# A change to a kernel

A Trainium2 kernel in raw Bass. Each change is traced through the code before it is run; then its result is given, and at the end why.

## The inputs

From the reference program:

~~~python
D_MODEL = 1024
BATCH = 1
SEQ = 256
DEPTH = 2
CTX_LEN = 256
GRID_W = 64
MIX_WIDTH = D_MODEL
A_WIDTH = MIX_WIDTH // 2
A_GROUPS = 4
A_GROUP_CH = A_WIDTH // A_GROUPS
A_CHUNK = 128
NA_HEADS = 8
NA_HEAD_DIM = (MIX_WIDTH - A_WIDTH) // NA_HEADS
NA_WIDTH = NA_HEADS * NA_HEAD_DIM
NA_WIN_ROWS = 8
NA_WIN_COLS = 16
O_NA_Q = 2 * A_WIDTH
O_NA_K = O_NA_Q + NA_WIDTH
O_NA_V = O_NA_K + NA_WIDTH
AB_IN_WIDTH = O_NA_V + NA_WIDTH
FN_WIDTH = MIX_WIDTH // 2
FN_GROUPS = 4
FN_GROUP_CH = FN_WIDTH // FN_GROUPS
GLA_HEADS = 4
GLA_VAL_WIDTH = MIX_WIDTH - FN_WIDTH
GLA_KEY_WIDTH = GLA_VAL_WIDTH // 2
GLA_DK = GLA_KEY_WIDTH // GLA_HEADS
GLA_DV = GLA_VAL_WIDTH // GLA_HEADS
GLA_LOW_RANK = 16
GLA_GATE_TEMP = 16.0
GLA_CHUNK = 64
O_Q = FN_WIDTH
O_K = O_Q + GLA_KEY_WIDTH
O_V = O_K + GLA_KEY_WIDTH
O_G = O_V + GLA_VAL_WIDTH
O_A = O_G + GLA_VAL_WIDTH
CD_IN_WIDTH = O_A + 2 * GLA_LOW_RANK
FFN_HIDDEN = -(-8 * D_MODEL // (3 * 256)) * 256
ROPE_BASE = 10000.0
RMS_EPS = 1e-6
def setup_inputs(seed=0):
    out = dict(first_inputs(seed))
    for name, value in second_inputs(seed + 1).items():
        if name != "x":
            out[name + "_2"] = value
    return out
def setup_inputs(seed=0):
    import zlib
    import numpy as np
    out = dict(_drawn_inputs(seed))
    spreads = {}
    factors = {'ab_sgu_norm_w': 4.17,
     'ab_sgu_b': 4.471,
     'ab_rel_bias': 4.228,
     'cd_decay_b_fwd': 5.575,
     'cd_decay_b_bwd': 6.329,
     'cd_head_norm_w': 4.107,
     'ev_ckv_gain_2': 6.802,
     'ev_sinks_2': 52.553,
     'od_pe_k_2': 37.632,
     'od_pe_v_2': 4.453}
    for name, (base, spread) in spreads.items():
        noise = np.random.default_rng([zlib.crc32(name.encode()), seed]).standard_normal(out[name].shape)
        drawn = base * np.exp(spread * noise) if base else spread * noise
        out[name] = jnp.asarray(drawn.astype(out[name].dtype))
    for name, factor in factors.items():
        out[name] = (out[name] * factor).astype(out[name].dtype)
    return out
~~~

## The kernel

This version passes the check below. Parts that the changes do not touch are left out, as marked.

~~~python
from contextlib import ExitStack
import itertools
import math
import numpy as np
import concourse.bass as bass
from concourse import mybir
F32 = mybir.dt.float32
U32 = mybir.dt.uint32
F32R = mybir.dt.float32r
ALU = mybir.AluOpType
ACT = mybir.ActivationFunctionType
AX_X = mybir.AxisListType.X
P = 128
D = 1024
DC = D // P
SEQ = 256
# ... lines 17 to 19 left out
FC = FFN // P
# ... lines 21 to 26 left out
TILES = 16
SLOT = TILES * P
RING = 6
# ... lines 30 to 51 left out
SLOTS_ADA = 16 * DC // TILES
# ... lines 53 to 61 left out
SLOTS_FFN = FC * 3 * DC // TILES
SLOTS_MOE = EXPERTS * (FE // P) * 3 * DC // TILES
SLOTS_EXPERT = SLOTS_MOE // EXPERTS
FFN_AT = [SLOTS_ADA + 10 + 4]
FFN_AT.append(FFN_AT[0] + SLOTS_FFN + 8 + 4 + 4)
FFN_AT.append(FFN_AT[1] + SLOTS_FFN + 8 + 4 + 4 + 4)
HIGH_AHEAD, LOW_AHEAD = 3, 2
N_SLOTS = SLOTS_ADA + 10 + 4 + SLOTS_FFN + 8 + 4 + SLOTS_FFN + 8 + 4 + 8 + SLOTS_FFN + 7 + 4 + 4 + 8 + SLOTS_MOE
# ... lines 70 to 72 left out
    def up(self, name, n=1):
        self.count[name] = self.count.get(name, 0) + n
        v = self.count[name]
        return v + self.i * self.per[name] if self.i is not None and name in self.per else v
    def enter(self, i, per):
        self.i, self.per, self.before = i, per, dict(self.count)
# ... lines 79 to 84 left out
def build(nc, stream, ada_stream, c_rows, small, x_t, ctx_t, mem_t, ab_bias, sgu, t5_bias, band_bias, cmp_bias, out):
    with ExitStack() as ctx:
# ... lines 87 to 89 left out
        def sem(name):
            if name not in sems:
                sems[name] = ctx.enter_context(nc.semaphore(name))
            return sems[name]
        with ExitStack() as plain:
            ring, hs, arena = (plain.enter_context(nc.sbuf_tensor(name, [P, cols], F32)) for name, cols in (
                ("ring", RING * SLOT),
                ("h_normed", DC * TT),
                ("arena", ARENA)))
        ring_part, hs_part = sb("ring_part", RING * SLOT, F32R), sb("h_part", DC * TT, F32R)
# ... lines 100 to 111 left out
        hv = hs[:, :].rearrange("p (c t) -> p c t", c=DC)
        h_part = hs_part[:, :].rearrange("p (c t) -> p c t", c=DC)
# ... lines 114 to 120 left out
        def area(at, cols, pattern=None, **dims):
# ... lines 122 to 124 left out
        def part_area(at, cols, pattern=None, **dims):
            v = arena_part[:, at:at + cols]
            return v.rearrange(pattern, **dims) if pattern else v
# ... lines 128 to 151 left out
        v_att = area(8192, 2048, "p (t c) -> p t c", t=4)
        gate_tmp = area(18784, 512)
        v_junk = rstd[:, :]
        AB_BIAS = ARENA - 5120
        ab_biasv = area(AB_BIAS, 4096, "p (h q k) -> p h q k", h=8, q=2)
        sgu_w = area(AB_BIAS + 4096, 512, "p (g q) -> p g q", g=4)
        sgu_b = area(AB_BIAS + 4608, 512, "p (g q) -> p g q", g=4)
        ab_high = part_area(11264, 4096, "p (c t) -> p c t", c=DC)
        mixed_high = part_area(2048, 4096, "p (c t) -> p c t", c=DC)
        ab_slot_high = {AB_AT + n: part_area(15360 + SLOT * (n % 2), SLOT) for n in range(10)}
        out_slot_high = {AB_AT + 10 + n: part_area(at, SLOT) for n, at in enumerate((10240, 6144, 0, 6144))}
        sq_out = area(8192, DC * TT, "p (c t) -> p c t", c=DC)
        in_high = part_area(0, 4096, "p (c t) -> p c t", c=DC)
        act_buf = area(17408, 512)
        act_low = part_area(4096, 2048, "p (f t) -> p f t", f=FB)
        act_high = part_area(6144, 2048, "p (f t) -> p f t", f=FB)
        down_acc = area(8192, 4096, "p (c t) -> p c t", c=DC)
        silu_buf = [area(12288 + 512 * i, 512) for i in range(2)]
        slot_high = [part_area(13312 + SLOT * i, SLOT) for i in range(2)]
        next_high = part_area(10240, DC * SEQ, "p (c t) -> p c t", c=DC)
        cd_high = part_area(6144, DC * TT, "p (c t) -> p c t", c=DC)
        lowrank_high, lowrank_low = (part_area(12288 + 256 * i, 256, "p (c n) -> p c n", c=DC) for i in range(2))
        def next_slot_high(j, slots, at=8192):
            first = FFN_AT[j] + SLOTS_FFN
# ... lines 176 to 181 stand in the diff
            nonlocal GA
            GA += cols
            return area(GA - cols, cols, pattern, **dims)
        fT = ga(1024, "p (g t) -> p g t", g=4)
        q_ro = ga(512, "p (c t) -> p c t", c=2)
        k_ro = ga(1024, "p (c t) -> p c t", c=2)
        g_silu = ga(1024, "p (h t) -> p h t", h=4)
        v_gla = ga(2048, "p (t c) -> p t c", t=4)
        lowT = ga(512)
        z_buf = ga(2048, "p (d c t) -> p d c t", d=2, c=2)
        cum = ga(2048, "p (d c t) -> p d c t", d=2, c=2)
        soft = ga(2048, "p (d c t) -> p d c t", d=2, c=2)
        qe = ga(1024, "p (d c t) -> p d c t", d=2, c=2)
        ke = ga(1024, "p (d c t) -> p d c t", d=2, c=2)
        k_dec = soft
        kd_tok = ga(2048, "p (d c t e) -> p d c t e", d=2, c=2, t=4)
        states = ga(2048, "p (d c n e) -> p d c n e", d=2, c=2, n=4)
        running = ga(512, "p (d c e) -> p d c e", d=2, c=2)
        attT = ga(2048, "p (d h t l) -> p d h t l", d=2, h=4, t=2)
        decay = ga(32, "p (d c n) -> p d c n", d=2, c=2)
        oT = ga(1024, "p (h t) -> p h t", h=4)
        o_sq = z_buf.rearrange("p d c t -> p (d c t)")[:, 0:1024].rearrange("p (h t) -> p h t", h=4)
        dft_ab = cum.rearrange("p d c t -> p (d c t)").rearrange("p (g t e) -> p g t e", g=4, t=2)
# ... lines 205 to 231 left out
        mem_keys = [area(10272, 1024, "p (c t) -> p c t", c=4), hv[:, 0:4, SEQ:TT]]
        mem_values = [area(11296, 1024, "p (t e) -> p t e", t=2).rearrange("p t (j e) -> p t j e", j=2),
                      hv[:, 4:8, SEQ:TT].rearrange("p (t j) e -> p t j e", t=2)]
        x_tok_high = part_area(0, 2048, "p (t e) -> p t e", t=2)
        x_tok_low = part_area(2048, 2048, "p (t e) -> p t e", t=2)
        x_e_high, x_e_low = (hs_part[:, at:at + 2048].rearrange("p (c s) -> p c s", c=DC) for at in (0, 2048))
        acc_high, acc_low = part_area(4096, 1024), part_area(5120, 1024)
        e_high = [part_area(6144 + 512 * i, 512, "p (f s) -> p f s", f=FB) for i in range(2)]
        e_low = [part_area(7168 + 512 * i, 512, "p (f s) -> p f s", f=FB) for i in range(2)]
        e_silu = [area(8192 + 512 * i, 512) for i in range(2)]
        e_hid = [area(9216 + 512 * i, 512) for i in range(2)]
        pick_T = part_area(10240, 512, "p (e t) -> p e t", e=2)
        slot_gate = area(10752, 2)
        pick = part_area(11264, 512, "p (t s) -> p t s", t=2)
        moe_high = [part_area(12288 + SLOT * i, SLOT) for i in range(RING)]
# ... lines 247 to 265 left out
        def moe_slot(n):
            r = (FIRST + n) % RING
            return slice(r * SLOT, (r + 1) * SLOT), moe_high[r]
        X2 = slice(0, SEQ)
# ... lines 270 to 319 left out
            def freed(self, turn):
                return free(self._turn(turn)[0]), self._nth(turn) + 1
# ... lines 322 to 341 left out
        class Weights:
# ... lines 343 to 350 left out
            def tiles(self, n=1):
# ... lines 352 to 354 left out
                at = self.t // TILES % RING * SLOT + self.t % TILES * P
                self.t += n
                return ring[:, at:at + n * P], first
            def slots(self, n):
                at = []
                for _ in range(n):
                    self.landed()
                    at.append(self.t // TILES % RING * SLOT)
                    self.t += TILES
                return [ring[:, a:a + SLOT] for a in at]
# ... lines 365 to 371 left out
        def products(book, w, n_out, rhs, cols, kc=DC, ready=None):
            pair = []
            if ready:
# ... lines 375 to 379 left out
                for k in range(kc):
                    ready(k)
                    for n, b in enumerate(pair):
# ... lines 383 to 397 left out
        def token_products(book, w, lhs, tiles, n=2, cols=512):
            parts = w.slots(n)
            per = SLOT // cols
# ... lines 401 to 410 left out
        def keep_busy(book, n, cols=SEQ):
# ... lines 412 to 427 left out
        def sum_pe(book, name, at, cols, chunks=DC):
# ... lines 429 to 446 left out
        def rstd_pe(book, cols, busy=0):
# ... lines 448 to 450 left out
        def root_act(book, cols, eps_at, n=D):
# ... lines 452 to 467 left out
        def squares_act(book, cols, ready, sq=None):
            sqrt_table()
            sq = sqv if sq is None else sq
            for c in range(DC):
                ready(c)
# ... lines 473 to 483 left out
        def rms_act(book, l, m, sides, ready):
            squares_act(book, SEQ * sides, ready)
# ... lines 486 to 488 left out
            for c in range(DC):
                for s in range(sides):
                    t = slice(SEQ * s, SEQ * (s + 1))
                    scaled_act(book, c == DC - 1 and s == sides - 1, last)
                    nc.scalar.activation(hv[:, c, t], hv[:, c, t], ACT.Identity, bias=shift(l, m, c, s))\
                        .then_inc(sem("h_ready"), 1)
        def rms_dve(book, l, m, sides):
            root_dve(book, SEQ * sides)
            b = spread_dve(book)
            for c in range(DC):
                for s in range(sides):
                    t = slice(SEQ * s, SEQ * (s + 1))
                    ins = nc.vector.scalar_tensor_tensor(hv[:, c, t], xv[:, c, t], scalev[:, l, m, c, s:s + 1],
                                                         PS[b][:, t], ALU.mult, ALU.mult)
                    scaled_dve(ins, c == DC - 1 and s == sides - 1, b)
        def residual_dve(book, l, m, sides, between=None):
            for c in range(DC):
# ... lines 506 to 512 left out
                if between:
                    between(c)
        def ln_pe(book, ready, at=X2):
            b = book.next_bank()
            book.eng.wait_ge(free(b), book.emptied())
            for c in range(DC):
                ready(c)
# ... lines 520 to 528 left out
        def ln_act(book, n, at=X2):
# ... lines 530 to 548 left out
        def ln_residual_dve(book, between=None):
            for c in range(DC):
                b = book.next_bank()
                book.eng.wait_ge(full(b), book.filled())
                nc.vector.scalar_tensor_tensor(xv[:, c, X2], xv[:, c, X2], ALPHA, PS[b][:, X2], ALU.mult, ALU.add)\
                    .then_inc(free(b), 1)
                if between:
                    between(c)
# ... lines 557 to 559 left out
        def low_dve(low, value, high):
            return nc.vector.tensor_tensor(low, value, high.bitcast(F32), ALU.subtract)
        def split_slot(book, n, i, used=None, per=RING, highs=None, cols=SLOT):
            if used is not None:
                book.eng.wait_ge(sem("slots_used"), used if i is None else used + i * per)
            landed = 16 * (n // RING + 1)
            book.eng.wait_ge(sem(f"slot_landed{n % RING}"), landed if i is None else landed + i * (16 * per // RING))
            at = slice(n % RING * SLOT, n % RING * SLOT + cols)
            high = (highs[n] if highs else slot_high[n % 2])[:, 0:cols]
            round_dve(book, high, ring[:, at])
            low_dve(ring_part[:, at], ring[:, at], high).then_inc(sem("slot_split"), 1)
        def slot_high_act(book, n, highs, fresh=False, used=None):
            if not fresh:
                book.eng.wait_ge(sem("slots_used"), n if used is None else used)
            book.eng.wait_ge(sem(f"slot_landed{n % RING}"), 16 * (n // RING + 1))
            nc.scalar.activation(highs[n], ring[:, n % RING * SLOT:(n % RING + 1) * SLOT], ACT.Copy)\
                .then_inc(sem("slot_rounded"), 1)
        def slot_low_dve(book, n, highs):
            at = slice(n % RING * SLOT, (n % RING + 1) * SLOT)
            book.eng.wait_ge(sem("slot_rounded"), book.up("slot_rounded"))
            low_dve(ring_part[:, at], ring[:, at], highs[n]).then_inc(sem("slot_split"), 1)
        def next_slots_act(book, j, highs):
            first = FFN_AT[j] + SLOTS_FFN
            book.eng.wait_ge(*book.freed(book.turn - DC - 1))
            slot_high_act(book, first, highs, fresh=True)
            slot_high_act(book, first + 1, highs, used=first)
        def next_low_dve(book, j, highs):
            def in_rest(f, i):
                if f == FFN_REST - 1:
                    slot_low_dve(book, FFN_AT[j] + SLOTS_FFN, highs)
            return in_rest
        def second_low_dve(book, j, highs, part):
            half_low_dve(book, FFN_AT[j] + SLOTS_FFN + 1, highs, part)
        def first_low_dve(book, j, highs, part):
            half_low_dve(book, FFN_AT[j] + SLOTS_FFN, highs, part)
        def half_low_dve(book, n, highs, part):
            cols = SLOT // 2
            if part == 0:
                book.eng.wait_ge(sem("slot_rounded"), book.up("slot_rounded"))
            at = slice(n % RING * SLOT + part * cols, n % RING * SLOT + (part + 1) * cols)
# ... lines 600 to 605 stand in the diff
            book.turn += 1
            shift_high_act(book, l, m, sides, in_high, book.freed(book.turn - 1))
        def shift_high_act(book, l, m, sides, high, last):
            for c in range(DC):
                for s in range(sides):
                    t = slice(SEQ * s, SEQ * (s + 1))
                    scaled_act(book, c == DC - 1 and s == sides - 1, last)
                    nc.scalar.activation(high[:, c, t], hv[:, c, t], ACT.Identity, bias=shift(l, m, c, s))\
                        .then_inc(sem("in_high"), 1)
        def rms_split_dve(book, l, m, sides, high=None, spread=None):
            high = in_high if high is None else high
            if spread is None:
                root_dve(book, SEQ * sides)
                spread = spread_dve(book)
            for c in range(DC + 1):
                for s in range(sides):
                    t = slice(SEQ * s, SEQ * (s + 1))
                    if c < DC:
                        ins = nc.vector.scalar_tensor_tensor(hv[:, c, t], xv[:, c, t], scalev[:, l, m, c, s:s + 1],
                                                             PS[spread][:, t], ALU.mult, ALU.mult)
                        scaled_dve(ins, c == DC - 1 and s == sides - 1, spread)
                for s in range(sides):
                    t = slice(SEQ * s, SEQ * (s + 1))
                    if c:
                        book.eng.wait_ge(sem("in_high"), book.up("in_high"))
                        ins = nc.vector.scalar_tensor_tensor(h_part[:, c - 1, t], hv[:, c - 1, t],
# ... lines 632 to 635 left out
        def ln_act_split(book, n, high=None):
# ... lines 637 to 662 left out
        def ln_dve(book, n, split=False, at=X2, high=None, gap=None):
# ... lines 664 to 678 left out
            for c in range(DC + split):
# ... lines 680 to 684 left out
                if c and split:
                    book.eng.wait_ge(sem("in_high"), book.up("in_high"))
                    nc.vector.scalar_tensor_tensor(h_part[:, c - 1, X2], xv[:, c - 1, at],
                                                   small_at("ln_b")[:, n * DC + c - 1:n * DC + c],
                                                   high[:, c - 1, X2].bitcast(F32), ALU.add, ALU.subtract)                        .then_inc(sem("in_split"), 1)
        def split_product(book, w, out_ap, high, low, start, stop, tile=None, highs=None):
# ... lines 691 to 695 left out
            w_high = (highs[n] if highs else slot_high[n % 2])[:, at:at + P]
            w_low = ring_part[:, n % RING * SLOT + at:n % RING * SLOT + at + P]
# ... lines 698 to 702 left out
        def split_products(book, w, n_out, high, low, cols, highs, ready="in_split"):
            pair = []
            for n in range(2):
                pair.append(book.next_bank())
                book.eng.wait_ge(free(pair[-1]), book.emptied())
            for k in range(DC):
                book.eng.wait_ge(sem(ready), book.up(ready))
                for n, b in enumerate(pair):
                    m = split_product(book, w, PS[b][:, 0:cols], high[:, k, 0:cols], low[:, k, 0:cols],
                                      k == 0, k == DC - 1, tile=n * DC + k, highs=highs)
                    if k == DC - 1:
                        m.then_inc(full(b), 1)
            w.t += TILES
            more_split_products(book, w, n_out - 2, high, low, cols, highs)
        def more_split_products(book, w, n_out, high, low, cols, highs):
            for n in range(n_out):
                b = book.next_bank()
                book.eng.wait_ge(free(b), book.emptied())
                for k in range(DC):
                    m = split_product(book, w, PS[b][:, 0:cols], high[:, k, 0:cols], low[:, k, 0:cols],
                                      k == 0, k == DC - 1, highs=highs)
                m.then_inc(full(b), 1)
        def split_token_products(book, w, high, low, tiles, highs, n=2, cols=512):
# ... lines 726 to 730 left out
            for k in range(DC):
# ... lines 732 to 734 left out
                w_high = highs[r][:, j * cols:(j + 1) * cols]
                w_low = ring_part[:, r % RING * SLOT + j * cols:r % RING * SLOT + (j + 1) * cols]
                for t, b in enumerate(banks):
# ... lines 738 to 747 left out
        def ffn_block_pe(book, w, low, cols, nf, first_use=False):
            pair = []
            if first_use:
# ... lines 751 to 753 left out
                for k in range(DC):
                    book.eng.wait_ge(sem("in_split"), book.up("in_split"))
                    for n, b in enumerate(pair):
# ... lines 757 to 790 left out
        def ffn_block_dve(book, cols, nf, n, i, ahead, between=None, final=None):
            todo = list(range(n + 2, n + ahead))
            for f in range(nf):
# ... lines 794 to 802 left out
                low_dve(low, act_buf[:, 0:cols], high).then_inc(sem("act_split"), 1)
                if todo:
                    split_slot(book, todo[0], i, used=todo.pop(0))
                if between:
                    between(f, i)
            for c in range(DC):
                if todo and c % 4 == 0:
                    split_slot(book, todo[0], i, used=todo.pop(0))
# ... lines 811 to 822 left out
        def ffn_pe(book, w, low, cols):
            assert w.t in [at * TILES for at in FFN_AT]
# ... lines 825 to 832 left out
        def ffn_act(book, cols, before_rest=None):
# ... lines 834 to 840 left out
        def ffn_begin_dve(book, j, cols, more=None, clear=True, at=(1, 4)):
            def between(c):
                if more:
                    more(c)
                if c in at:
                    split_slot(book, FFN_AT[j] + at.index(c), None)
                elif c == 2 and clear:
                    nc.vector.memset(down_acc[:, :, 0:cols], 0.0)
            return between
        def ffn_dve(book, j, cols, keep, final, in_loop=None, in_rest=None):
            with nc.vector.Fori(0, FFN_LOOPS) as i:
                book.enter(i, 16, {"rounded": FB + SLOTS_BLOCK})
                ffn_block_dve(book, cols, FB, FFN_AT[j], i, SLOTS_BLOCK + 2, in_loop)
# ... lines 854 to 859 left out
            ffn_block_dve(book, cols, FFN_REST, FFN_AT[j] + FFN_LOOPS * SLOTS_BLOCK, None, FFN_REST * 3 * DC // TILES,
# ... lines 861 to 881 left out
        def by_turns(lists):
            for m in range(max(map(len, lists))):
                for u, one in enumerate(lists):
                    if m < len(one):
                        yield u, m, one[m]
        def attention_pe(book, steps):
            turned, outs = {}, []
            for what, a in order(len(steps)):
                units = steps[a]["units"]
                if what == "S":
                    for unit in units:
                        b = book.fill(score_bank(unit["n"]))
                        book.eng.wait_ge(free(b), book.emptied())
                    for u, m, (to, q, k) in by_turns([unit["scores"] for unit in units]):
                        ins = nc.tensor.matmul(to, q, k, start=True, stop=True)
                        if m == len(units[u]["scores"]) - 1:
                            ins.then_inc(full(score_bank(units[u]["n"])), 1)
                elif what == "T":
                    book.eng.wait_ge(sem("probs_ready"), book.up("probs_ready"))
                    turned[a] = []
                    for unit in units:
                        b = book.fill(turned_bank(unit["n"]))
                        turned[a].append(book.turn - 1)
                        book.eng.wait_ge(free(b), book.emptied())
                        for j, e in enumerate(unit["turns"]):
                            ins = nc.tensor.transpose(PS[b][:, j * P:(j + 1) * P], e, ident)
                        ins.then_inc(full(b), 1)
                elif steps[a]["outs"]:
                    for taken in turned[a]:
                        book.eng.wait_ge(*book.freed(taken))
                    b = book.fill(out_bank(a))
                    outs.append(book.turn - 1)
                    book.eng.wait_ge(free(b), book.emptied())
                    values = [unit["values"] for unit in units]
                    for u, m, (to, v, p, first, last) in by_turns(values if steps[a]["halves"] else [sum(values, [])]):
                        ins = nc.tensor.matmul(to, v, p, start=first, stop=last)
                    for to, r in steps[a]["late"] or ():
                        ins = nc.tensor.matmul(to, r.broadcast_to([P, 64]), ident, start=True, stop=True)
                    ins.then_inc(full(b), 1)
            return outs[-2:]
        def attention_act(book, steps):
            for what, a in order(len(steps)):
                st = steps[a]
                units = st["units"]
                if what == "S":
                    book.eng.wait_ge(sem("scores_ready"), book.up("scores_ready"))
                    segs, per = st["segs"], st["n"] // len(units)
                    for u, unit in enumerate(units):
# ... lines 930 to 944 left out
                elif what == "T":
                    for u, unit in enumerate(units):
# ... lines 947 to 952 left out
                        nc.scalar.activation(dst[:, 0:cols], PS[b][:, 0:cols], ACT.Copy).then_inc(free(b), 1)
                elif st["outs"]:
                    b = book.fill(out_bank(a))
                    book.eng.wait_ge(full(b), book.filled())
                    if st["late"]:
                        for dst, out, factor in st["outs"]:
                            nc.scalar.activation(dst, factor, ACT.Copy).then_inc(sem("out_factor"), 1)
                        continue
                    for dst, src in st["outs"]:
                        ins = nc.scalar.activation(dst, src, ACT.Copy)
                    ins.then_inc(free(b), 1)
        def attention_dve(book, steps):
            turned, outs = {}, []
            def late_out():
                b, pairs = outs.pop(0)
# ... lines 968 to 999 left out
            for what, a in order(len(steps)):
                st = steps[a]
                units, segs, n = st["units"], st["segs"], st["n"]
                if what == "S":
# ... lines 1004 to 1009 left out
                    for u, unit in enumerate(units):
# ... lines 1011 to 1046 left out
                    if outs:
# ... lines 1048 to 1060 left out
                elif st["outs"]:
                    b = book.fill(out_bank(a))
                    if st["late"]:
                        outs.append((b, st["outs"]))
            while outs:
# ... lines 1066 to 1068 left out
        def step(a, units, n, seg, scale, outs, extra=0, gate=None, mask=None, sink=None, joint=False, keep=None,
# ... lines 1070 to 1072 left out
            used = whole_seg[:, :, 0:seg + 1] if sink is not None else whole_seg[:, :, 0:seg]
            return dict(units=units, n=n, segs=used, maxed=used, scale=scale, outs=outs, gate=gate, mask=mask,
# ... lines 1075 to 1086 left out
        def ab_steps():
            steps = []
            for c in range(4):
                for t in range(3):
# ... lines 1091 to 1110 left out
                    if t < 2:
                        steps.append(step(a, units, 2, TT, 64 ** -0.5,
                                          [(hv[:, 4 + c, t * P:(t + 1) * P], PS[o][:, 0:P], PS[o][:, SEQ:SEQ + P])],
                                          late=[(PS[o][half(u), SEQ:SEQ + P], late_r(a)[:, u:u + 1])
                                                for u in range(2)]))
                    else:
                        steps.append(step(a, units, 4, SEQ, 64 ** -0.5,
                                          [(hv[:, 4 + c, SEQ:TT], PS[o][:, X2], PS[o][:, SEQ:TT])],
# ... lines 1119 to 1143 left out
        def band_steps():
            steps = []
            for t, first in ((1, 0), (1, 2), (0, 0)):
# ... lines 1147 to 1161 left out
                steps.append(step(
                    a, units, 2 * heads, seg, 64 ** -0.5,
                    [(hv[:, 4 + first:4 + first + heads, t * P:(t + 1) * P], bank_at(o, heads, P))], extra=1, sink=sinks))
                steps[-1]["sink_at"] = steps[-1]["sink_at"].rearrange("p (g i) o -> p g (i o)", g=2)
            return steps
        def cross_steps(layer):
            xk, xvv = mem_keys[layer], mem_values[layer]
            steps = []
            for h in range(4):
# ... lines 1171 to 1177 left out
                steps.append(step(h, [one], 2, SEQ, 128 ** -0.5, [(hv[:, h, X2], PS[o][:, X2])], copy_dve=True))
            return steps
        def nsa_steps():
# ... lines 1181 to 1196 left out
            for t, heads in ((1, 1), (0, 2)):
                for i0 in range(0, 8, heads):
# ... lines 1199 to 1224 left out
                    steps.append(step(a, units, 4 * heads, nk, 64 ** -0.5,
                                      [(hv[:, i0:i0 + heads, t * P:(t + 1) * P], bank_at(o, heads, P))], gate=gate))
# ... lines 1227 to 1229 left out
        def _(pe):
            bk = Book(pe)
            w = Weights(bk)
            h_all = lambda k: hv[:, k, :]
            h_x = lambda k: hv[:, k, 0:SEQ]
# ... lines 1235 to 1238 left out
            def out_products(mixed, sides, outs, kc=DC):
                for taken in outs:
                    pe.wait_ge(*bk.freed(taken))
                products(bk, w, DC, lambda k: mixed(k), SEQ * sides, kc)
# ... lines 1243 to 1277 left out
            split_products(bk, w, 4, ab_high, h_part, TT, ab_slot_high)
            split_token_products(bk, w, ab_high, h_part, 4, ab_slot_high)
            more_split_products(bk, w, 8, ab_high, h_part, TT, ab_slot_high)
            split_token_products(bk, w, ab_high, h_part, 4, ab_slot_high)
# ... lines 1282 to 1292 left out
            attention_pe(bk, ab_steps())
            split_products(bk, w, DC, mixed_high, h_part, TT, out_slot_high, ready="mixed_split")
# ... lines 1295 to 1297 left out
            ffn_pe(bk, w, h_part, TT)
# ... lines 1299 to 1301 left out
            split_products(bk, w, 6, cd_high, h_part, SEQ, cd_slot_high)
            b = bk.next_bank()
            pe.wait_ge(free(b), bk.emptied())
            for k in range(DC):
                pe.wait_ge(sem("in_split"), bk.up("in_split"))
                m = split_product(bk, w, PS[b][:, :], cd_high[:, k, :], h_part[:, k, :], k == 0, k == DC - 1,
                                  highs=cd_slot_high)
            m.then_inc(full(b), 1)
            marks["cd_normed"] = bk.count["in_split"]
            more_split_products(bk, w, 1, cd_high, h_part, TT, cd_slot_high)
            more_split_products(bk, w, 4, cd_high, h_part, SEQ, cd_slot_high)
            split_token_products(bk, w, cd_high, h_part, 4, cd_slot_high)
# ... lines 1314 to 1316 left out
            for k in range(DC):
                for lhs, x in ((lowrank_high, cd_high), (lowrank_high, h_part), (lowrank_low, cd_high)):
# ... lines 1319 to 1430 left out
            out_products(h_x, 1, [])
# ... lines 1432 to 1435 left out
            ffn_pe(bk, w, h_part, SEQ)
# ... lines 1437 to 1439 left out
            split_products(bk, w, 15, next_high, h_part, SEQ, ev_slot_high)
# ... lines 1441 to 1485 left out
            outs = attention_pe(bk, dsa_steps())
            uv = small_at("w_uv", "p (h n) -> p h n", h=8)
            for taken in outs:
# ... lines 1489 to 1494 left out
            outs = attention_pe(bk, band_steps())
            out_products(h_x, 1, outs)
            def ln(ready):
                ln_pe(bk, ready)
            def last_products(c):
                pe.wait_ge(*bk.freed(bk.turn - 9 + c))
            def cross(n):
                keep_busy(bk, 1)
                products(bk, w, 4, x_x, SEQ, ready=lambda k: pe.wait_ge(sem("ln_ready"), bk.up("ln_ready")))
                for taken in bk.all_freed(bk.turn - 4, 4):
                    pe.wait_ge(*taken)
                outs = attention_pe(bk, cross_steps(n // 3))
                out_products(h_x, 1, outs, 4)
# ... lines 1508 to 1512 left out
            ffn_pe(bk, w, h_part, SEQ)
            ln(last_products)
            keep_busy(bk, 1)
            split_products(bk, w, 12, next_high, h_part, SEQ, od_slot_high)
            split_token_products(bk, w, next_high, h_part, 2, od_slot_high, n=1, cols=2 * P)
# ... lines 1518 to 1526 left out
                    m = nc.tensor.matmul(PS[b][r:r + 32, 0:P], blk[:, kv, q, :], parts[s][:, jj * P:(jj + 1) * P],
                                         start=q < 4, stop=q >= 28)
                    if jj == 0:
                        m.then_inc(sem("slots_used"), 1)
                m.then_inc(full(b), 1)
            for kv in range(2):
                pe.wait_ge(*bk.freed(bk.turn - 2))
                b = bk.next_bank()
                pe.wait_ge(free(b), bk.emptied())
                nc.tensor.matmul(PS[b][:, 0:32], quarters[kv], small_at("fold"), start=True, stop=True)\
                    .then_inc(full(b), 1)
            for taken in bk.all_freed(bk.turn - 2, 2):
                pe.wait_ge(*taken)
            b = bk.next_bank()
            pe.wait_ge(free(b), bk.emptied())
            for g in range(2):
                m = nc.tensor.matmul(PS[b][half(g), 0:15], small_at("w2_k"), hid[0][:, g, 0:15], start=True, stop=True)
            m.then_inc(full(b), 1)
            b = bk.next_bank()
            pe.wait_ge(free(b), bk.emptied())
            for j in range(4):
                for g in range(2):
                    m = nc.tensor.matmul(PS[b][32 * j:32 * j + 15, g * 64:(g + 1) * 64], hid[1][:, g, 0:15],
                                         small_at("w2_v"), start=True, stop=True)
# ... lines 1551 to 1558 stand in the diff
            pair = []
            for t in range(2):
                pair.append(bk.next_bank())
                pe.wait_ge(free(pair[-1]), bk.emptied())
            router = small_at("w_router", "p (c n) -> p c n", c=DC)
            for k in range(DC):
                pe.wait_ge(sem("ln_ready"), bk.up("ln_ready"))
                for t, b in enumerate(pair):
                    m = nc.tensor.matmul(PS[b][:, 0:EXPERTS], xv[:, k, t * P:(t + 1) * P], router[:, k, :],
                                         start=k == 0, stop=k == DC - 1)
                    if k == DC - 1:
                        m.then_inc(full(b), 1)
            for t in range(2):
                for hc in range(2):
                    b = bk.next_bank()
                    pe.wait_ge(free(b), bk.emptied())
                    for c in range(4):
                        m = nc.tensor.transpose(PS[b][:, c * P:(c + 1) * P], xv[:, 4 * hc + c, t * P:(t + 1) * P],
                                                ident)
                    m.then_inc(full(b), 1)
            pe.wait_ge(sem("chosen"), bk.up("chosen", 2))
            b = bk.next_bank()
            pe.wait_ge(free(b), bk.emptied())
            nc.tensor.matmul(PS[b][:, 0:8], small_at("earlier"), e_one[:, 0, :], start=True, stop=True)
# ... lines 1583 to 1588 left out
            def gather():
                pe.wait_ge(sem("picked"), bk.up("picked"))
                x_turns.clear()
                for n, b in enumerate(GATHER_BANKS):
# ... lines 1593 to 1624 left out
            with nc.tensor.Fori(0, times) as i:
# ... lines 1626 to 1645 left out
                def turn_hidden(f_blk, ready):
                    b = bk.fill(6 + f_blk % 2)
                    pe.wait_ge(free(b), bk.emptied())
                    pe.wait_ge(*bk.freed(ready))
# ... lines 1650 to 1675 left out
                def scatter(e, down_turn):
                    added = []
                    for cc, b in enumerate(SCATTER_BANKS):
# ... lines 1679 to 1734 left out
        def _(act):
            bk = Book(act)
            def to(dst, func=ACT.Copy, rows=slice(0, P), cols=TT, scale=1.0):
# ... lines 1738 to 1747 left out
            for j in range(2):
                m = nc.scalar.activation(ada_row[0:2, j * 512:(j + 1) * 512], PS[b][32 * j:32 * j + 2, :], ACT.Copy)
# ... lines 1750 to 1784 left out
            def mixed_high_act(c):
                nc.scalar.activation(mixed_high[:, c, :], hv[:, c, :], ACT.Copy).then_inc(sem("mixed_high"), 1)
# ... lines 1787 to 1811 left out
            def cd_high_act(s):
                t = slice(SEQ * s, SEQ * (s + 1))
                for c in range(DC):
                    scaled_act(bk, s == 1 and c == DC - 1, spread_freed)
                    nc.scalar.activation(cd_high[:, c, t], hv[:, c, t], ACT.Identity, bias=shift(1, 0, c, s))\
# ... lines 1817 to 1819 left out
            slot_high_act(bk, FFN_AT[0] + SLOTS_FFN + 2, cd_slot_high, fresh=True)
# ... lines 1821 to 1832 left out
            def mem_out(layer):
                for c in range(4):
                    to(mem_keys[layer][:, c, :], cols=SEQ)
                for t in range(2):
                    b = bk.next_bank()
                    act.wait_ge(full(b), bk.filled())
                    nc.scalar.activation(mem_values[layer][:, t, :, :], PS[b][:, :].rearrange("p (j e) -> p j e", j=2),
                                         ACT.Copy).then_inc(free(b), 1)
# ... lines 1841 to 1869 left out
            for g in range(4):
                to(hv[:, g, X2], cols=SEQ)
# ... lines 1872 to 1887 left out
            for c in range(DC):
# ... lines 1889 to 1892 left out
                nc.scalar.activation(next_high[:, c, :], xv[:, c, X2], ACT.Copy).then_inc(sem("in_high"), 1)
# ... lines 1894 to 1916 left out
            for h in range(8):
                to(hv[half(h % 2), h // 2, X2], rows=half(h % 2), cols=SEQ)
# ... lines 1919 to 1921 left out
            def split_high(n, i=None):
# ... lines 1923 to 1926 left out
                nc.scalar.activation(high, ring[:, where], ACT.Copy).then_inc(sem("moe_high"), 1)
            def cross(n):
                for c in range(4):
                    to(xq[:, c, :], cols=SEQ)
                attention_act(bk, cross_steps(n // 3))
                bk.turn += DC
                if n == 4:
                    for slot in range(HIGH_AHEAD):
                        split_high(slot)
                if n == 1:
                    return ln_act_split(bk, n)
                ln_act(bk, n)
            bk.up("in_split", 6 * DC)
            shift_stream = cross(1)
            ffn_act(bk, SEQ, shift_stream)
            next_slots_act(bk, 2, od_slot_high)
            ln_act_split(bk, 2, next_high)()
            for c in range(8):
                to(q_oT[:, c, :], cols=SEQ)
            bk.turn += 4 + 2
            to(gates[:, :, :].rearrange("p t e -> p (t e)"), ACT.Sigmoid, cols=96)
            for kv in range(2):
                to(quarters[kv], cols=P)
            for kv in range(2):
# ... lines 1951 to 1956 stand in the diff
            bk.turn += 2
            for t in range(2):
                for hc in range(2):
                    b = bk.next_bank()
                    act.wait_ge(full(b), bk.filled())
                    nc.scalar.activation(x_tok_high[:, t, hc * 512:(hc + 1) * 512], PS[b][:, :], ACT.Copy)\
                        .then_inc(sem("x_tok_high"), 1)
            def gathered():
                for n, b in enumerate(GATHER_BANKS):
                    bk.fill(b)
                    act.wait_ge(full(b), bk.filled())
                    dst = (x_e_high if n < 4 else x_e_low)[:, 2 * (n % 4):2 * (n % 4) + 2, :]
                    nc.scalar.activation(dst.rearrange("p c s -> p (c s)"), PS[b][:, :], ACT.Copy)\
                        .then_inc(free(b), 1)
            def picks_turned():
                b = bk.fill(4)
                act.wait_ge(full(b), bk.filled())
                nc.scalar.activation(pick_T.rearrange("p e t -> p (e t)"), PS[b][:, :], ACT.Copy).then_inc(free(b), 1)
                b = bk.fill(5)
                act.wait_ge(full(b), bk.filled())
                nc.scalar.activation(slot_gate, PS[b][:, 0:2], ACT.Copy).then_inc(free(b), 1)
                act.wait_ge(*bk.freed(bk.turn - 1))
            bk.turn += 1
            act.wait_ge(sem("top_gap"), bk.up("top_gap"))
# ... lines 1981 to 1983 left out
            with nc.scalar.Fori(0, times) as i:
# ... lines 1985 to 1993 left out
                def hidden_high(f_blk):
                    b = bk.fill(6 + f_blk % 2)
                    act.wait_ge(full(b), bk.filled())
                    nc.scalar.activation(e_high[f_blk % 2].rearrange("p f s -> p (f s)"), PS[b][:, :], ACT.Copy)\
                        .then_inc(sem("hid_high"), 1)
                def down_high(e, n):
                    b = bk.fill(4 + n)
                    act.wait_ge(full(b), bk.filled())
                    nc.scalar.activation(acc_high[:, n * 512:(n + 1) * 512], PS[b][:, :], ACT.Copy,
# ... lines 2003 to 2028 left out
        def _(dve):
# ... lines 2030 to 2109 left out
            for g in range(4):
# ... lines 2111 to 2117 left out
                nc.vector.tensor_tensor(hv[:, g, :], gate_tmp, uT[:, g, :], ALU.mult).then_inc(sem("sgu_ready"), 1)
# ... lines 2119 to 2121 left out
            for c in range(DC):
                dve.wait_ge(sem("mixed_high"), bk.up("mixed_high"))
                low_dve(h_part[:, c, :], hv[:, c, :], mixed_high[:, c, :]).then_inc(sem("mixed_split"), 1)
# ... lines 2125 to 2133 left out
            residual_dve(bk, 0, 0, 2, between=ffn_begin_dve(bk, 0, TT, out_chunks, clear=False, at=(4, 5)))
# ... lines 2135 to 2180 left out
            def split_cd(n):
                at = FFN_AT[0] + SLOTS_FFN + n
                split_slot(bk, at, None, used=at, highs=cd_slot_high)
# ... lines 2184 to 2188 left out
            for n in range(2 * DC + 1):
                if n < 2 * DC:
                    c, s = chunks[n]
                    t = slice(SEQ * s, SEQ * (s + 1))
                    ins = nc.vector.scalar_tensor_tensor(hv[:, c, t], xv[:, c, t], scalev[:, 1, 0, c, s:s + 1],
                                                         PS[spread][:, t], ALU.mult, ALU.mult)
                    scaled_dve(ins, n == 2 * DC - 1, spread)
                if n:
# ... lines 2197 to 2199 left out
                    nc.vector.scalar_tensor_tensor(h_part[:, c, t], hv[:, c, t], shift(1, 0, c, s),
                                                   cd_high[:, c, t].bitcast(F32), ALU.add, ALU.subtract)\
                        .then_inc(sem("in_split"), 1)
                if n == DC:
                    for k in (1, 2):
                        slot_low_dve(bk, FFN_AT[0] + SLOTS_FFN + k, cd_slot_high)
# ... lines 2206 to 2210 left out
            low_dve(lowrank_low, wl, lowrank_high).then_inc(sem("lowrank_split"), 1)
# ... lines 2212 to 2270 left out
            for d in range(2):
                for c in range(2):
                    run = running[:, d, c, :]
                    for part in range(2):
# ... lines 2275 to 2281 left out
                        for k, n in enumerate(steps[:n_steps]):
# ... lines 2283 to 2304 left out
            for hp in range(2):
                b = spread_dve(bk)
                for hh in range(2):
# ... lines 2308 to 2316 left out
                    nc.vector.tensor_tensor(hv[:, 4 + h, X2], oT[:, h, :], g_silu[:, h, :], ALU.mult)\
                        .then_inc(sem("gla_ready"), 1)
            residual_dve(bk, 1, 0, 1, between=ffn_begin_dve(bk, 1, SEQ, at=(0, 3)))
# ... lines 2320 to 2325 left out
            for c in range(DC + 1):
# ... lines 2327 to 2334 left out
                if c:
                    dve.wait_ge(sem("in_high"), bk.up("in_high"))
                    low_dve(h_part[:, c - 1, X2], xv[:, c - 1, X2], next_high[:, c - 1, :])\
                        .then_inc(sem("in_split"), 1)
            def split_ev(n, cols=SLOT):
                at = FFN_AT[1] + SLOTS_FFN + n
                split_slot(bk, at, None, used=at if n > 2 else None, highs=ev_slot_high, cols=cols)
# ... lines 2342 to 2351 left out
            split_ev(7, SLOT // 2)
# ... lines 2353 to 2393 left out
            ln_residual_dve(bk)
            ln_dve(bk, 0)
            def cross(n, between=None):
                bk.turn += 4
                attention_dve(bk, cross_steps(n // 3))
                ln_residual_dve(bk, between)
                ln_dve(bk, n, split=n == 1)
            cross(1, between=ffn_begin_dve(bk, 2, SEQ, at=(0, 3)))
# ... lines 2402 to 2410 left out
            def split_od(n):
                at = FFN_AT[2] + SLOTS_FFN + n
                split_slot(bk, at, None, used=at if n > 2 else None, highs=od_slot_high)
# ... lines 2414 to 2416 left out
            nc.vector.memset(blk[:, :, :, :], 0.0).then_inc(sem("blk_cleared"), 1)
            bk.turn += 8
            for n in range(3, 6):
                split_od(n)
            to(kcT, cols=SEQ)
            split_od(6)
            for dst in (vcT, ksT, kwT):
                to(dst, cols=SEQ)
            for kv, (src, pe_name) in enumerate(((kcT, "pe_k"), (vcT, "pe_v"))):
                dve.wait_ge(*bk.freed(bk.turn - 4 + kv))
                dve.wait_ge(sem("blk_cleared"), 1)
                for g in range(2):
                    part = src[half(g), :]
                    win = bass.AP(part.tensor, part.offset, [list(part.ap[0]), [1, 32], [16, 15]])
                    emb = small_at(pe_name)[half(g), :].rearrange("p (q z) -> p q z", z=1)
                    m = nc.vector.tensor_tensor(blk[half(g), kv, :, 16 * g:16 * g + 15], win,
                                                emb.broadcast_to([64, 32, 15]), ALU.add)
                m.then_inc(sem("windows_ready"), 1)
            for t in range(2):
                to(vs_vw[:, t, :], cols=2 * P)
            dve.wait_ge(*bk.freed(bk.turn))
            bk.turn += 1
            nc.vector.memset(score_at(2, 512), 0.0)
            for t in range(2):
# ... lines 2441 to 2446 stand in the diff
            nc.vector.tensor_copy(kcmpT[:, 0:15], PS[b][:, 0:15]).then_inc(free(b), 1)
            b = bk.next_bank()
            dve.wait_ge(full(b), bk.filled())
            for j in range(4):
                rows = slice(32 * j, 32 * j + 15)
# ... lines 2452 to 2458 stand in the diff
                where, high = moe_slot(n)
                low_dve(ring_part[:, where], ring[:, where], high).then_inc(sem("moe_split"), 1)
            def before_experts(c):
                if c in (1, 3):
                    split_low(c // 2)
                elif c == 6:
                    for table in (e_pos, e_in, e_gate):
                        nc.vector.memset(table[:, :, EXPERTS * PASSES:], 0.0)
            cross(4, between=before_experts)
            for t in range(2):
                to(logits[:, t, :], cols=EXPERTS)
            for t in range(2):
                dve.wait_ge(*bk.freed(bk.turn - 2 + t))
                nc.vector.max(top_l[:, t, :], logits[:, t, :]).then_inc(sem("dve_step"), 1)
            for t in range(2):
                dve.wait_ge(sem("dve_step"), bk.up("dve_step"))
                ins = nc.vector.max_index(whole[:, 8 * t:8 * t + 8], top_l[:, t, :], logits[:, t, :])
            ins.then_inc(sem("dve_step"), 1)
            nc.vector.tensor_tensor(stats[:, 32:34], top_l[:, :, 1], top_l[:, :, 0], ALU.subtract)\
                .then_inc(sem("top_gap"), 1)
            dve.wait_ge(sem("dve_step"), bk.up("dve_step"))
            nc.vector.tensor_copy(top_i[:, :, :].rearrange("p t e -> p (t e)"), whole[:, 0:16]).then_inc(sem("dve_step"), 1)
            dve.wait_ge(sem("dve_step"), bk.up("dve_step"))
            eid = small_at("expert_id")
# ... lines 2483 to 2543 left out
            for t in range(2):
                for n, weight in enumerate((w1, w2)):
# ... lines 2546 to 2559 left out
            with nc.vector.Fori(0, times) as i:
# ... lines 2561 to 2571 left out
                def hidden_low(f_blk):
                    b = bk.fill(6 + f_blk % 2)
                    dve.wait_ge(sem("hid_high"), bk.up("hid_high"))
                    low_dve(e_low[f_blk % 2].rearrange("p f s -> p (f s)"), PS[b][:, :],
# ... lines 2576 to 2583 left out
                def add_tokens():
                    for b in SCATTER_BANKS:
                        dve.wait_ge(free(b), bk.filled_in[b] + i * PASS_BANKS[b])
                    for cc, b in enumerate(SCATTER_BANKS):
# ... lines 2588 to 2660 left out
        def _(sp):
            def load(n, i=None, per=0, at=None):
# ... lines 2663 to 2668 left out
                sp.dma_start(ring[:, n % RING * SLOT:(n % RING + 1) * SLOT], stream[at, :, :])\
# ... lines 2670 to 2703 left out
        f, before = slice(512 * b, 512 * b + 512), slice(512 * b - 512, 512 * b)
# ... lines 2705 to 2790 left out
    for name, (at, w) in COL.items():
        table[:, at:at + w] = s[name]
    return table
def _layout(i):
# ... lines 2795 to 2832 left out
    flat, at = stream.transpose(0, 2, 1, 3), 0
# ... lines 2834 to 2854 left out
    arrays = [stream.reshape(N_SLOTS, P, SLOT), ada, c_rows, _small(i), turned(i["x"][0]), turned(i["ctx"][0]),
# ... lines 2856 to 2871 left out
~~~

## The check

Each version is built for the chip and then run in the instruction-level simulator with its race detector on. The run must end, and the outputs must be finite and agree with the reference within bounds. A version can fail by a data race, a semaphore race, a deadlock, NaN or inf, wrong values, a read of memory that it has not written, or a refusal by the build. The simulator fills memory that was never written with NaN and refuses most reads of bytes that still belong to an earlier tile.

## Change 1, to the kernel above

~~~diff
--- before.py
+++ after.py
@@ -176,6 +176,10 @@
             highs = {first + 1 + i: slot_high[(first + i) % 2] for i in range(slots - 1)}
             return highs | {first: part_area(at, SLOT)}
         cd_slot_high = next_slot_high(0, 8, 10240)
+        EV_OUT, OD_OUT = FFN_AT[2] - 8, FFN_AT[2] + SLOTS_FFN + 11
+        ev_out_high = {EV_OUT + n: part_area(at, SLOT) for n, at in enumerate((0, 4352, 13312, 0))}
+        od_out_high = {OD_OUT + n: part_area(at, SLOT) for n, at in enumerate((8192, 10240, 15360, 8192))}
+        ev_mixed, od_mixed = (part_area(at, DC * SEQ, "p (c t) -> p c t", c=DC) for at in (6400, 13312))
         ev_slot_high, od_slot_high = next_slot_high(1, 8), next_slot_high(2, 7)
         GA = 0
         def ga(cols, pattern=None, **dims):
@@ -600,6 +604,18 @@
             ins = low_dve(ring_part[:, at], ring[:, at], highs[n][:, part * cols:(part + 1) * cols])
             if part:
                 ins.then_inc(sem("slot_split"), 1)
+        def mixed_act(book, high):
+            for c in range(DC):
+                nc.scalar.activation(high[:, c, :], hv[:, c, X2], ACT.Copy).then_inc(sem("mixed_high"), 1)
+        def mixed_low_dve(book, high, n, highs):
+            for c in range(DC):
+                book.eng.wait_ge(sem("mixed_high"), book.up("mixed_high"))
+                low_dve(h_part[:, c, X2], hv[:, c, X2], high[:, c, :]).then_inc(sem("mixed_split"), 1)
+            split_slot(book, n + 2, None, highs=highs)
+            def between(c):
+                if c == 3:
+                    split_slot(book, n + 3, None, used=n + 3, highs=highs)
+            return between
         def rms_split_act(book, l, m, sides, ready, sq=None):
             squares_act(book, SEQ * sides, ready, sq)
             root_act(book, SEQ * sides, 0)
@@ -1551,8 +1567,8 @@
             m.then_inc(full(b), 1)
             for taken in bk.all_freed(bk.turn - 8, 8):
                 pe.wait_ge(*taken)
-            outs = attention_pe(bk, nsa_steps())
-            out_products(h_x, 1, outs)
+            attention_pe(bk, nsa_steps())
+            split_products(bk, w, DC, od_mixed, h_part, SEQ, od_out_high, ready="mixed_split")
             ln(last_products)
             cross(3)
             keep_busy(bk, 1)
@@ -1951,6 +1967,7 @@
                 to(hid[kv].rearrange("p g n -> p (g n)"), ACT.Gelu_apprx_tanh, cols=32)
             bk.turn += 2
             attention_act(bk, nsa_steps())
+            mixed_act(bk, od_mixed)
             bk.turn += DC
             ln_act(bk, 3)
             cross(4)
@@ -2441,6 +2458,8 @@
                 g0 = gates[:, t, 0:48:3]
                 nc.vector.tensor_scalar(g0, g0, small_at("cmp_row_ok")[:, t:t + 1], None, ALU.mult).then_inc(sem("dve_step"), 1)
                 dve.wait_ge(sem("dve_step"), bk.up("dve_step"))
+            for n in range(2):
+                split_slot(bk, OD_OUT + n, None, highs=od_out_high)
             bk.turn += 4
             b = bk.next_bank()
             dve.wait_ge(full(b), bk.filled())
@@ -2452,7 +2471,7 @@
                 ins = nc.vector.tensor_copy(v_cmp[rows, j, :, :].rearrange("p g e -> p (g e)"), PS[b][rows, 0:P])
             ins.then_inc(free(b), 1)
             attention_dve(bk, nsa_steps())
-            ln_residual_dve(bk)
+            ln_residual_dve(bk, mixed_low_dve(bk, od_mixed, OD_OUT, od_out_high))
             ln_dve(bk, 3)
             def split_low(n):
                 dve.wait_ge(sem("moe_high"), bk.up("moe_high"))
~~~

### Trace

1. Hunks in order.
 - Hunk 1 adds `EV_OUT`, `OD_OUT`, `ev_out_high`, `od_out_high`, `ev_mixed` and `od_mixed`. The od views cover arena columns 8192, 10240 and 15360 (2048 wide each) and 13312 to 15360.
 - Hunk 2 adds `mixed_act` (ACT reads `hv`, writes a high part, increments `mixed_high`) and `mixed_low_dve` (DVE waits `mixed_high`, writes `h_part`, increments `mixed_split`, splits slots n+2 and n+3).
 - Hunk 3 (PE) drops `outs` from the nsa attention and replaces `out_products` with `split_products(..., ready="mixed_split")`.
 - Hunk 4 (ACT) puts `mixed_act(bk, od_mixed)` directly after `attention_act(bk, nsa_steps())`.
 - Hunk 5 (DVE) splits `OD_OUT` and `OD_OUT + 1` before the attention.
 - Hunk 6 (DVE) passes `mixed_low_dve(...)` as `between` of `ln_residual_dve`.

2. Slot numbers. `N_SLOTS` ends with `SLOTS_FFN + 7 + 4 + 4 + 8 + SLOTS_MOE`. From `FFN_AT[2] + SLOTS_FFN` come 7 od projection slots, then 4 window slots, then 4 output slots. `OD_OUT = FFN_AT[2] + SLOTS_FFN + 11` is the first output slot. 8 output chunks of 8 tiles are 64 tiles, which is 4 slots of 16. The `ev_` names are defined but used by no printed line. The numbering agrees.

3. Do the high areas hit live data? 10240 to 12288 covers `next_high` and most of `mem_keys[0]` and `mem_values[0]` (10272 to 12320). The remaining crosses are `cross(3)` and `cross(4)`; `n // 3` is 1 for both, so they read index 1, which lies in `hv[:, ..., SEQ:TT]`. Layer 0 is dead by then. `next_high` feeds the od projections, which PE runs before the compression products; DVE consumes those projections before hunk 5. 8192, 13312 and 15360 previously held od slot highs from the same projections. The nsa scratch addresses are in omitted lines, so overlap with them is undetermined.

4. Slot hand-off. DVE splits in the order `OD_OUT`, +1, +2, +3, the order in which PE consumes them. +2 goes to 15360 and needs no output slot to be used first. +3 reuses 8192, the home of `OD_OUT + 0`, and waits `slots_used` for `OD_OUT + 3`. That wait stands after DVE has released the bank of chunk c = 3. Chunks 0 to 3 use slots +0 and +1; chunks 4 and 5 use +2, already split, so PE can advance to the awaited value if its banks are free. The first chunks' banks have been released. No cycle shows.

5. Counters. `mixed_high` and `mixed_split` were used in the ab layer, 8 each. Now ACT increments `mixed_high` 8 more times and DVE raises its `book.up` 8 times; DVE increments `mixed_split` 8 times and PE waits 8 times inside `split_products`. The chunk order is 0 to 7 on each side, so the values match. `mixed_act` takes no bank, so `bk.turn += DC` after it still matches the 8 product banks.

6. Which engine writes `hv` during the nsa attention? The nsa step is built with `[(hv[:, i0:i0 + heads, t * P:(t + 1) * P], bank_at(o, heads, P))], gate=gate`, a pair with no `late`. In `attention_act` the output branch is:
 `for dst, src in st["outs"]: ins = nc.scalar.activation(dst, src, ACT.Copy)` followed by `ins.then_inc(free(b), 1)`.
 In `attention_dve` the same branch only does bookkeeping unless `late` is set. So ACT writes `hv`, and its completion is announced on `free(b)`.

7. Run the steps. `for t, heads in ((1, 1), (0, 2))` gives first 8 groups with one chunk each (`hv[:, 0, 128:256]` to `hv[:, 7, 128:256]`), then groups i0 = 0, 2, 4, 6 writing `hv[:, i0:i0 + 2, 0:128]`. The last write is `hv[:, 6:8, 0:128]`; the one before it is `hv[:, 4:6, 0:128]`.

8. What orders those writes before the reader? Before the change `outs = attention_pe(...)` returned the last two out turns, and `out_products(h_x, 1, outs)` executed `pe.wait_ge(*bk.freed(taken))` for each. Hunk 3 removes both waits. The new reader is ACT: `nc.scalar.activation(high[:, c, :], hv[:, c, X2], ACT.Copy)`, and `mixed_act` has no `wait_ge` at all.

9. Are older writes covered? PE waits `free(b)` with `book.emptied()` before refilling an out bank, and ACT then waits that bank's `full`. If the out banks alternate, which the `outs[-2:]` return suggests, every write except the last two is ordered transitively. For the last two, nothing follows on ACT that waits for their `free` increment.

10. The suspicion is whether ACT's queue order alone makes the write visible. Trip c = 0 reads `hv[:, 0, 0:256]`, whose last writer is older. Trips c = 4 and 5 read `hv[:, 4:6, 0:128]`; c = 6 and 7 read `hv[:, 6:8, 0:128]`, only a few queued instructions after that write was issued. Queue FIFO is issue order. The Trainium skill's VectorE page states that a same-engine read after write without a semaphore is unsafe; it measured stale data, including for a ScalarE accumulator output read as the next operation's scale, although one intervening DVE operation removed the staleness there. It gives no completion guarantee for a later ACT read of `hv`.

11. The kernel itself follows that rule. `picks_turned` has ACT write `slot_gate`, increment `free(b)` and then execute `act.wait_ge(*bk.freed(bk.turn - 1))` on its own increment. On DVE, `to(logits...)` is followed by `dve.wait_ge(*bk.freed(...))`, and the `blk` memset is awaited through `blk_cleared` although many DVE instructions stand between. Distance on a queue is not taken there as ordering. No line closes step 10: the reads of chunks 4 to 7 are unordered with ACT's last output copies.

12. Does the DVE side add another hazard? `low_dve(h_part[:, c, X2], hv[:, c, X2], high[:, c, :])` waits `mixed_high` for that chunk, so ACT's read of `hv` precedes the overwrite if `h_part` and `hs` share storage. Columns SEQ to TT, holding memory keys and values, are untouched.

13. Operand legality. ACT Copy into an F32R part view and DVE subtract with `high.bitcast(F32)` are the forms already used for `mixed_high` and `h_part`. The shapes are 128 by 256 on all operands. Closed.

14. Weighing. Slot numbers, counters, areas and the hand-off hold as far as printed lines show. The one fault is the missing wait in `mixed_act`: the order is absent on every schedule, and a race detector should meet it at c = 4 or c = 6 before values matter. The forecast is a data race on `hv` between ACT's last nsa output copies and the new ACT copies into `od_mixed`. The residual doubt is whether the detector orders accesses of one engine.

Verdict before the run: it fails with a data race (chance of passing: 10 in 100).

### Result

The version failed with a data race.

~~~text
RaceCondition: Single-core race (core 0)
READ(h_normed) without proper synchronization with prior op WRITE(h_normed) which is Activation instruction #682, but this READ is only synchronized with Activation instructions through #681.
Prior Instruction I-16239 : ACT Activation wait:S[bank_full6]>=83 out=[dt.float32@h_normed_set+2048:[[4096, 128], [512, 2], [1, 128]]] in=[dt.float32@bank6_set:[[512, 128], [1, 256]], 0, 1, 0] func=ActivationFunctionType.Copy  update:S[bank_free6]++1
Current Instruction I-16246 : ACT Activation out=[dt.float32r@arena_part_set+14336:[[25440, 128], [1, 256]]] in=[dt.float32@h_normed_set+2048:[[4096, 128], [1, 256]], 0, 1, 0] func=ActivationFunctionType.Copy  update:S[mixed_high]++1
~~~

## Trying a fix

Step 8's missing waits, left open at step 10: Activation #682 writes `hv[:, 4:6, 0:128]` (`h_normed_set+2048`) and signals `bank_free6`; `mixed_act` at c = 4 (`arena_part_set+14336`) is synchronized only through #681. ACT must await both last out turns, covering chunks 6 and 7 too.

~~~diff
--- before.py
+++ after.py
@@ -937,4 +937,5 @@
             return outs[-2:]
         def attention_act(book, steps):
+            outs = []
             for what, a in order(len(steps)):
                 st = steps[a]
@@ -971,4 +972,5 @@
                     b = book.fill(out_bank(a))
                     book.eng.wait_ge(full(b), book.filled())
+                    outs.append(book.turn - 1)
                     if st["late"]:
                         for dst, out, factor in st["outs"]:
@@ -978,4 +980,5 @@
                         ins = nc.scalar.activation(dst, src, ACT.Copy)
                     ins.then_inc(free(b), 1)
+            return outs[-2:]
         def attention_dve(book, steps):
             turned, outs = {}, []
@@ -1967,5 +1970,7 @@
                 to(hid[kv].rearrange("p g n -> p (g n)"), ACT.Gelu_apprx_tanh, cols=32)
             bk.turn += 2
-            attention_act(bk, nsa_steps())
+            outs = attention_act(bk, nsa_steps())
+            for taken in outs:
+                act.wait_ge(*bk.freed(taken))
             mixed_act(bk, od_mixed)
             bk.turn += DC
~~~

ACT now waits for its own last two `free` increments before any read of `hv`; DVE inherits the order through `mixed_high`. Both increments are issued earlier on ACT, so no cycle arises if ACT's `freed` counts match PE's, as `picks_turned` suggests. The remaining risk is an overlap of the new high areas with nsa scratch at left-out lines, which the first race may have hidden. A pass is likelier than not. Chance of passing: 77 in 100.

The patched version passed the check.

The pass confirms the cause and, in the check, the `freed` counts on ACT and the areas that the forecast left open from omitted lines; the patched version was not run on a chip. The patch cures the fault and keeps the change. "ACT must await both" says too much: the message counts ACT instructions "through #681", so the last copy's wait would likely cover both. The waits also stand before the copies of chunks 0 to 3, which read no bytes that the last two output copies write.

## Why change 1 failed

The rule, from the message: queue order on one engine does not order a read after a write. Before the change PE was the reader, and `out_products` waited `bk.freed(taken)` for both turns of `outs[-2:]`.

The VectorE page likewise reports stale same-engine reads, but says one intervening DVE operation removed them. Here the i0 = 6 copy and c = 0 to 3 stand between, so harm on a chip is unclear (not run).

The trace in hindsight. The cause was reached as well as the outcome. Steps 8 to 10 decided it, and they hold.

Step 9 rested on a guess, "If the out banks alternate"; coverage through #681, with #682 the second-last output copy, agrees with its conclusion. Step 3 left the nsa scratch addresses open, and step 4 assumed free banks; the patched version's pass shows no fault from either in the check. The first result settles step 14's residual doubt: the detector does check these two ACT accesses against each other and does not take their queue order as ordering. Step 3 is wrong that DVE consumes the od projections: ACT takes the first eight banks into `q_oT`, DVE skips them with `bk.turn += 8` and takes the next four; nothing in the verdict turned on it.

To carry over. When a read of a buffer moves from one engine to another, even to the engine that wrote it, list the waits that went with the old reader and check that the new read is ordered after the completion of the last write to the bytes it reads, by its own wait, by an explicit drain if its engine is also the writer, or through another engine's wait, since queue order is not counted as order for such a read.
